# A change to a kernel

A Trainium2 kernel in raw Bass. Each change is traced through the code before it is run; then its result is given, and at the end why.

## The inputs

From the reference program:

~~~python
D_MODEL = 1024
BATCH = 1
SEQ = 512
DEPTH = 1
DEC_BATCH = 8
DEC_SEQ = 4
PAST_LEN = 512
PAGE_SIZE = 128
ATTN_W = D_MODEL // 2
POOL_W = D_MODEL - ATTN_W
HEAD_DIM = 64
QK_HEAD = 2 * HEAD_DIM
VAL_DIM = 2 * HEAD_DIM
N_HEADS = ATTN_W // VAL_DIM
QK_W = N_HEADS * QK_HEAD
POOL_WINDOWS = (2, 4, 8, 16)
N_POOL_GROUPS = len(POOL_WINDOWS)
POOL_GROUP_W = POOL_W // N_POOL_GROUPS
POOL_BUF = max(POOL_WINDOWS) - 1
IN_W = POOL_W + 2 * QK_W + N_HEADS * VAL_DIM
MIX_W = POOL_W + N_HEADS * VAL_DIM
N_EXPERTS = 32
TOP_K = 4
D_FF = D_MODEL
SWIGLU_LIMIT = 7.0
SWIGLU_ALPHA = 1.702
EXPERT_BLOCK = 128
Q_BLOCK = 128
RMS_EPS = 1e-6
NEG_INF = -1e30
kernel_name = 'hymba_pool_diffattn_moe_step'
_drawn_inputs = setup_inputs
def setup_inputs(seed: int = 0) -> dict:
    key = jax.random.key(seed)
    ks = jax.random.split(key, 26)
    f32 = jnp.float32
    n_pages = PAST_LEN // PAGE_SIZE
    n_used = DEC_BATCH * n_pages
    n_phys = n_used + max(1, n_used // 4)
    def nrm(k, shape, s):
        return jax.random.normal(k, shape, f32) * s
    page_table = jax.random.permutation(ks[5], n_phys)[:n_used].reshape(DEC_BATCH, n_pages).astype(jnp.int32)
    return {
        'x_prompt': nrm(ks[0], (BATCH, SEQ, D_MODEL), 1.0),
        'x_sample': nrm(ks[1], (DEC_BATCH, DEC_SEQ, D_MODEL), 1.0),
        'state_pool': nrm(ks[2], (DEPTH, DEC_BATCH, POOL_BUF, POOL_W), 1.0),
        'cache_k': nrm(ks[3], (DEPTH, n_phys, PAGE_SIZE, N_HEADS, QK_HEAD), 1.0),
        'cache_v': nrm(ks[4], (DEPTH, n_phys, PAGE_SIZE, N_HEADS, VAL_DIM), 1.0),
        'page_table': page_table,
        'norm1_g': 1.0 + nrm(ks[6], (DEPTH, D_MODEL), 0.02),
        'w_in': nrm(ks[7], (DEPTH, D_MODEL, IN_W), D_MODEL ** -0.5),
        'pool_w': nrm(ks[8], (DEPTH, N_POOL_GROUPS, POOL_GROUP_W, POOL_GROUP_W), POOL_GROUP_W ** -0.5),
        'pool_scale': 1.0 + nrm(ks[9], (DEPTH, POOL_W), 0.1),
        'lambda_q1': nrm(ks[10], (DEPTH, HEAD_DIM), 0.1),
        'lambda_k1': nrm(ks[11], (DEPTH, HEAD_DIM), 0.1),
        'lambda_q2': nrm(ks[12], (DEPTH, HEAD_DIM), 0.1),
        'lambda_k2': nrm(ks[13], (DEPTH, HEAD_DIM), 0.1),
        'subln_g': 1.0 + nrm(ks[14], (DEPTH, VAL_DIM), 0.02),
        'w_out': nrm(ks[15], (DEPTH, MIX_W, D_MODEL), MIX_W ** -0.5),
        'norm2_g': 1.0 + nrm(ks[16], (DEPTH, D_MODEL), 0.02),
        'router_w': nrm(ks[17], (DEPTH, D_MODEL, N_EXPERTS), D_MODEL ** -0.5),
        'router_b': nrm(ks[18], (DEPTH, N_EXPERTS), 0.01),
        'w1': nrm(ks[19], (DEPTH, N_EXPERTS, D_MODEL, 2 * D_FF), D_MODEL ** -0.5),
        'b1': nrm(ks[20], (DEPTH, N_EXPERTS, 2 * D_FF), 0.01),
        'w2': nrm(ks[21], (DEPTH, N_EXPERTS, D_FF, D_MODEL), D_FF ** -0.5),
        'b2': nrm(ks[22], (DEPTH, N_EXPERTS, D_MODEL), 0.01),
        'normf_g': 1.0 + nrm(ks[23], (D_MODEL,), 0.02),
    }
def setup_inputs(seed=0):
    import zlib
    import numpy as np
    out = dict(_drawn_inputs(seed))
    spreads = {}
    factors = {'lambda_q1': 3.948, 'b1': 8.0, 'b2': 8.0, 'normf_g': 2.903}
    for name, (base, spread) in spreads.items():
        noise = np.random.default_rng([zlib.crc32(name.encode()), seed]).standard_normal(out[name].shape)
        drawn = base * np.exp(spread * noise) if base else spread * noise
        out[name] = jnp.asarray(drawn.astype(out[name].dtype))
    for name, factor in factors.items():
        out[name] = (out[name] * factor).astype(out[name].dtype)
    return out
~~~

## The kernel

This version passes the check below. Parts that the changes do not touch are left out, as marked.

~~~python
import math
from contextlib import ExitStack
import numpy as np
import concourse.bass as bass
from concourse import mybir
ALU = mybir.AluOpType
ACT = mybir.ActivationFunctionType
F32 = mybir.dt.float32
F32R = mybir.dt.float32r
I32 = mybir.dt.int32
U32 = mybir.dt.uint32
AX = mybir.AxisListType.X
P = 128
D = 1024
# ... lines 15 to 19 left out
NT = len(TILES)
H = 4
HD = 64
PAST = 512
PAGES = 4
POOLW = 512
BUF = 15
NE = 32
TOPK = 4
KT = D // P
EPS = 1e-6
LAMBDA_INIT = 0.2
LIMIT = 7.0
GATED_TOP = 7.0 / (1.0 + math.exp(-1.702 * 7.0))
WINDOWS = (2, 4, 8, 16)
SLOPES = [2.0 ** (-8.0 * (h + 1) / H) for h in range(H)]
MASKED = 1e34
RAW, RING = 4, 4
CH = 2048
W1C, W2C = 8, 4
PER = W1C + W2C
PRO = 12
TABLE = NE + 3
SPARE = NE + 2
UNUSED = 65536.0
A_V, A_QT, A_KT, A_DIST = 0, 2560, 4736, 6912
A_KN, A_BAND, A_US = 8000, 10560, 12352
A_XN, A_SQ1 = 8000, 9024
A_P, A_A, A_AT, A_ON, A_SQ = 8000, 10048, 11072, 12096, 12608
A_S, A_PT = 10240, 11328
A_H, A_XG, A_OH = 0, 5120, 6144
A_ACT, A_G, A_SIG, A_L, A_Y, A_TMP = 7168, 8192, 9216, 10240, 11264, 12288
A_G2, A_H2T, A_SQ2, A_RW = 8192, 6144, 9216, 5120
A_RT, A_TRI, A_CUM = 5376, 5888, 10240
A_LAM, A_GSUB = 12864, 13120
ARENA = 13312
FINAL = (4, 0, 1, 2, 3)
SLOT_H = (0, 1, 3, 4, 2)
C_ID, C_IOTA = 0, 128
C_TOK = C_IOTA + 640
C_NEGM, C_M0, C_M1, C_SLOPE = C_TOK + 5, C_TOK + 6, C_TOK + 7, C_TOK + 8
C_EYE = C_TOK + 9
C_EPS = C_EYE + NE
NCONST = C_EPS + 1
def constants():
    c = np.zeros((P, NCONST), np.float32)
    p = np.arange(P)
    c[:, C_ID:C_ID + P] = np.eye(P)
    c[:, C_IOTA:C_IOTA + 640] = np.arange(640)
    c[:, C_TOK:C_TOK + 5] = p[:, None] + P * np.arange(5)
    c[:, C_NEGM] = np.where(p >= NE, -1, 0)
# ... lines 71 to 77 stand in the diff
    d[:, :512] = np.where(dist >= 0, dist, MASKED)
    q = p % NS
    d[:, 512:1024] = PAST + q[:, None] - np.arange(PAST)[None, :]
    for t in range(2):
        for i in range(P):
            b = 4 * t + i // 32
            for j in range(q[i] + 1):
                d[i, 1024 + 32 * t + NS * b + j] = q[i] - j
    band = np.zeros((P, 4, 3, P), np.float32)
    sband = np.zeros((P, 4, 2, 32), np.float32)
    t, s = np.arange(P)[None, :], p[:, None]
    for g, w in enumerate(WINDOWS):
        here = (t - s >= 0) & (t - s < w)
        band[:, g, 0] = here / np.minimum(w, t + 1.0) - (t == s)
        band[:, g, 1] = here / float(w) - (t == s)
        band[:, g, 2] = ((t + P - s) < w) / float(w)
        for b in range(NB):
            for n in range(NS):
                for j in range(BUF):
                    sband[b * BUF + j, g, 0, b * NS + n] = (BUF + n - j < w) / w
                for j in range(n + 1):
                    sband[b * NS + j, g, 1, b * NS + n] = (n - j < w) / w - (n == j)
    bands = np.concatenate([band.reshape(P, -1), sband.reshape(P, -1)], 1)
    tri = np.concatenate([p[:, None] < p[None, :], np.ones((P, P), bool)], 1).astype(np.float32)
    return {"c_misc": c, "c_dist": d, "c_band": bands, "c_tri": tri}
def units():
    out = []
    for c in range(8):
        if c in (2, 3):
            out += [(c, "q", hh, part) for hh in range(2) for part in range(2)]
        else:
            out += [(c, "u" if c < 2 else "k" if c < 6 else "v", t, 0) for t in range(NT)]
    return out
UNITS = units()
LAST_UNIT = [max(i for i, u in enumerate(UNITS) if u[0] == c) + 1 for c in range(8)]
def build(nc, a):
    x_in = [(a["x_prompt"].rearrange("b t d -> (b t) d"), 128 * t) for t in range(4)]
    x_in.append((a["x_sample"].rearrange("b t d -> (b t) d"), 0))
    w_in = a["w_in"][0].rearrange("(k p) n -> p k n", p=P)
    w_out = a["w_out"][0].rearrange("(k p) n -> p k n", p=P)
    h2_dram = nc.dram_tensor("h2_rows", [NTOK, D], F32).ap()
    y_dram = nc.dram_tensor("expert_rows", [NTOK * TOPK, D], F32).ap()
    with ExitStack() as ctx:
        def sb(name, shape, dt=F32):
            return ctx.enter_context(nc.sbuf_tensor(name, shape, dt))
        def sem(name):
            return ctx.enter_context(nc.semaphore(name))
        raw = sb("raw", [P, RAW, CH])
        hi = sb("hi", [P, RING, CH], F32R)
        lo = sb("lo", [P, RING, CH], F32R)
# ... lines 128 to 136 stand in the diff
        pt = sb("pt", [1, NB * PAGES], I32)
        top = sb("top", [P, 8])
        topi = sb("topi", [P, 8], U32)
        topf = sb("topf", [P, 4])
        gate = sb("gate", [P, NT, 4])
        rank = sb("rank", [P, NT, TABLE])
        vals = sb("vals", [P, NT, TABLE, 2])
        rank_c = sb("rank_c", [P, NT])
        vals_c = sb("vals_c", [P, NT, 2])
        unused = sb("unused", [P, 2])
        idx = sb("idx", [P, TABLE, 2], U32)
        idx_g = sb("idx_g", [P, 1], U32)
        idx_s = sb("idx_s", [P, 1], U32)
        cnt = sb("cnt", [1, NE + 8], I32)
        cntf = sb("cntf", [1, 8])
        ps = ctx.enter_context(nc.psum_tensor("ps", [P, 8, 512], F32))
        def A(at, *shape):
            n = int(np.prod(shape))
            v = ar[:, at:at + n]
            if len(shape) == 2:
                v = v.rearrange("p (a b) -> p a b", a=shape[0])
            if len(shape) == 3:
                v = v.rearrange("p (a b c) -> p a b c", a=shape[0], b=shape[1])
            return v
        ident = cst[:, C_ID:C_ID + P]
        lamv, gsub = A(A_LAM, 4 * HD), A(A_GSUB, P)
        slots = A(6784, P)
        rbias, lgt, sel, oh4, kv4 = A(A_RT, NE), A(A_RT + 32, NE), A(A_RT + 64, NT, NE), A(A_RT + 224, 4, NE), A(A_RT + 352, 4, NE)
        before = A(A_CUM, NT + 1, NE)
        tri, ones = A(A_TRI, P), A(A_TRI + P, P)
        iota = cst[:, C_IOTA:C_IOTA + 640]
        v_nat, q_t, k_t = A(A_V, NT, 512), A(A_QT, H, NTOK), A(A_KT, H, NTOK)
        dist, dist_s = A(A_DIST, 512), A(A_DIST + 512, 576)
        k_nat, u_smp = A(A_KN, NT, 512), A(A_US, 512)
        u_nat = raw[:, 3, :].rearrange("p (t n) -> p t n", t=4)
        band = A(A_BAND, 4, 3, P)
        sband = A(A_BAND + 1536, 4, 2, 32)
        x_buf = raw[:, 1, :].rearrange("p (a n) -> p a n", a=2)
        xn, g1 = [raw[:, 2, 0:D], A(A_XN, D)], raw[:, 2, D:2 * D]
        state, pw = raw[:, 1, 0:512], raw[:, 1, 512:1024].rearrange("p (g n) -> p g n", g=4)
        d_t = [raw[:, 1, 1024:1568], raw[:, 2, 0:544]]
        page = raw[:, 0:3, :].rearrange("p s (a n) -> p (s a) n", a=4)
        kt_s, q_blk = raw[:, 3, 0:1024].rearrange("p (a n) -> p a n", a=2), raw[:, 3, 1024:2048].rearrange("p (a n) -> p a n", a=32)
        pr = A(A_P, 4, 512)
        aa, at_sb = A(A_A, 2, 512), A(A_AT, 2, 512)
        o_nat, o_sq = A(A_ON, 512), A(A_SQ, 512)
        s_smp, p_t = A(A_S, 2, 544), A(A_PT, 2, 5, 64)
        p_cols = A(A_PT, 2 * 5 * 64 + 32)
        h_res, xg, onehot = A(A_H, NT, D), A(A_XG, D), A(A_OH, NT, P)
        act, glu, lin, y_sb = (A(v, D) for v in (A_ACT, A_G, A_L, A_Y))
        g2, h2_t, rw = A(A_G2, D), A(A_H2T, 2, D), A(A_RW, KT, NE)
        h2 = raw[:, 3, :].rearrange("p (a n) -> p a n", a=2)
        sq1, sq2 = A(A_SQ1, D), A(A_SQ2, D)
        eps = cst[:, C_EPS:C_EPS + 1]
        choices = [A(A_XG, 4 * D), A(A_XG + 4 * D, 4 * D)]
        choices += [y[:, i:i + 2, :].rearrange("p s n -> p (s n)").bitcast(F32) for y, i in ((hi, 0), (hi, 2), (lo, 0))]
        def y_fin(t):
            return raw[:, t // 2, D * (t % 2):D * (t % 2) + D]
# ... lines 195 to 211 left out
        s_bh, s_lam, s_lame = sem("bias_rounded"), sem("lambda_dots"), sem("lambda_exps")
# ... lines 213 to 263 left out
        def further_blocks(eng, body):
            most = eng.value_load(cnt[0:1, NE:NE + 1], min_val=0, max_val=NTOK)
            with eng.If(most > P):
                ran = eng.alloc_register("blocks_ran")
                eng.reg_mov(ran, 0)
                with eng.Fori(0, NE) as e:
                    many = eng.value_load(cnt[0:1, bass.ds(e, 1)], min_val=0, max_val=NTOK)
# ... lines 271 to 276 left out
        def _(sp):
# ... lines 278 to 289 left out
            sp.dma_start(g1, a["norm1_g"].to_broadcast([P, D])).then_inc(s_g1, 16)
            load_x(1)
            sp.dma_start(cst[:], a["c_misc"]).then_inc(s_g1, 16)
# ... lines 293 to 297 left out
            for half in range(2):
                rows = slice(NE * half, NE * half + NE)
                sp.dma_start(ar[rows, 0:2 * D], a["b1"][0]).then_inc(s_cst, 16)
                sp.dma_start(ar[rows, 2 * D:3 * D], a["b2"][0]).then_inc(s_cst, 16)
            for i, n in enumerate(("lambda_q1", "lambda_k1", "lambda_q2", "lambda_k2")):
                sp.dma_start(lamv[:, i * HD:(i + 1) * HD], a[n].to_broadcast([P, HD])).then_inc(s_cst, 16)
            sp.dma_start(gsub, a["subln_g"].to_broadcast([P, P])).then_inc(s_cst, 16)
# ... lines 305 to 307 left out
            sp.dma_start(ar[:, A_DIST:A_DIST + 1088], a["c_dist"]).then_inc(s_cst, 16)
            sp.dma_start(ar[:, A_BAND:A_BAND + 1792], a["c_band"]).then_inc(s_cst, 16)
# ... lines 310 to 317 left out
            def load_pages(cache, b, s):
# ... lines 319 to 324 left out
                for n in range(PAGES):
                    sp.dma_start(page[:, PAGES * (s % 3) + n, :],
                                 a[cache][0][bass.ds(number[b * PAGES + n], 1)].rearrange("a t h d -> (a t) (h d)")).then_inc(s_pg[s % 3], 16)
# ... lines 328 to 331 left out
            def load_expert(ck, j, e, k, second_half):
                if second_half:
                    src = a["w2"][0][bass.ds(e, 1), 256 * k:256 * k + 256, :].rearrange("a (k p) n -> p (a k) n", p=P)
                    dst = raw[:, ck.raw_slot(j), :].rearrange("p (k n) -> p k n", k=2)
                else:
                    src = a["w1"][0][bass.ds(e, 1), P * k:P * k + P, :].rearrange("a p n -> (a p) n")
                    dst = raw[:, ck.raw_slot(j), :]
                return sp.dma_start(dst, src).then_inc(s_raw[ck.raw_slot(j)], 16)
# ... lines 340 to 344 left out
                    sp.wait_ge(s_h2t, NT)
                    sp.wait_ge(s_h2d, 16 * NT)
                if j == 5:
                    sp.wait_ge(s_gat, 16)
                if j >= RAW:
                    sp.wait_ge(s_lo, PRO + j - RAW + 1)
                load_expert(start, j, 0, j, False)
            def body_loads(n):
                ck = Chunks(PRO + W1C, n)
                for j in range(PER):
                    sp.wait_ge(s_lo, ck.number(j) - RAW + 1)
                    if j < W1C:
                        load_expert(ck, j, n + 1, j, False)
                    else:
                        load_expert(ck, j, n, j - W1C, True)
            body_loads(0)
            with sp.Fori(1, NE - 1) as n:
                body_loads(n)
            tail = Chunks(PRO + W1C + PER * (NE - 1), 0)
            for j in range(W2C):
                sp.wait_ge(s_lo, tail.number(j) - RAW + 1)
                load_expert(tail, j, NE - 1, j, True)
            sp.wait_ge(s_tab, 3)
            def further(e, r, i):
                ck = Chunks(EXTRA, i)
                for j in range(PER):
                    sp.wait_ge(s_lo, ck.number(j) - RAW + 1)
                    load_expert(ck, j, e, j % W1C, j >= W1C)
                sp.wait_ge(s_sca, i * 16 + 16 * (NE + 1))
                sp.sem_inc(s_carry, 1)
            further_blocks(sp, further)
            sp.wait_ge(s_pc, PER * NE)
            sp.wait_ge(s_gat, 16 * (NE + 2))
            sp.wait_ge(s_sca, 16 * NE)
            sp.dma_start(raw[:, 3, 0:D], a["normf_g"].rearrange("(a n) -> a n", a=1).to_broadcast([P, D])).then_inc(s_gf, 16)
            y_rows = y_dram.rearrange("(t k) d -> t (k d)", k=TOPK)
            for t in FINAL:
                r, n = TILES[t]
                sp.dma_start(choices[t][0:n, :], y_rows[r:r + n, :]).then_inc(s_fy[t], 16)
            y_out = [(a["y_prompt"].rearrange("b t d -> (b t) d"), 128 * t) for t in range(4)] + [(a["y_sample"].rearrange("b t d -> (b t) d"), 0)]
            for p, t in enumerate(FINAL):
                n = TILES[t][1]
                if p < 3:
                    sp.wait_ge(s_fo, p + 1)
                else:
                    sp.wait_ge(s_fd, p - 2)
                dst, o = y_out[t]
                sp.dma_start(dst[o:o + n, :], y_fin(t)[0:n, :]).then_inc(s_out, 16)
            sp.wait_ge(s_out, 16 * NT)
            sp.wait_ge(s_outp, 16 * 5)
        @block.gpsimd
        def _(pool):
# ... lines 397 to 402 stand in the diff
            lin_bias = ar[0:2 * NE, 0:2 * D].rearrange("p (n two) -> p two n", two=2)[:, 1, :]
            pool.tensor_scalar(lin_bias, lin_bias, 1.0, None, ALU.add).then_inc(s_b1, 1)
            pool.wait_ge(s_ze, LAST_UNIT[1])
            pool.dma_start(a["new_pool_prompt"][0, 0], u_nat[P - BUF:P, 3, :]).then_inc(s_ust, 16)
            pool.dma_start(a["new_pool_sample"][0, :, BUF - NS:BUF, :], u_smp[0:32, :]).then_inc(s_ust, 16)
            pool.dma_start(a["new_pool_sample"][0, :, 0:BUF - NS, :], a["state_pool"][0, :, NS:BUF, :]).then_inc(s_outp, 16)
            def store(nat, prompt, sample):
                pool.dma_start(a[prompt][0, 0].rearrange("(t p) h d -> p t (h d)", p=P), nat[:, 0:4, :]).then_inc(s_outp, 16)
                pool.dma_start(a[sample][0].rearrange("b t h d -> (b t) (h d)"), nat[0:32, 4, :]).then_inc(s_outp, 16)
            pool.wait_ge(s_ze, LAST_UNIT[5])
            store(k_nat, "new_k_prompt", "new_k_sample")
            pool.wait_ge(s_ze, LAST_UNIT[7])
            store(v_nat, "new_v_prompt", "new_v_sample")
            pool.wait_ge(s_ust, 32)
            pool.wait_ge(s_po, 4)
            pool.memset(q_blk, 0.0).then_inc(s_qb, 1)
            pool.wait_ge(s_a, 16)
            pool.wait_ge(s_pv, 16)
            pool.wait_ge(s_ate, 16)
            pool.wait_ge(s_outp, 16 * 5)
            pool.memset(p_cols, 0.0).then_inc(s_pcz, 1)
            def reload_x(t, signal):
                src, r = x_in[t]
                n = TILES[t][1]
                pool.dma_start(h_res[0:n, SLOT_H[t], :], src[r:r + n, :]).then_inc(signal, 16)
            reload_x(0, s_xr[0])
            reload_x(1, s_xr[0])
            pool.wait_ge(s_qb, 2)
            pool.wait_ge(s_sss, NB * H)
            reload_x(2, s_xr[1])
            reload_x(3, s_xr[1])
            pool.dma_start(g2, a["norm2_g"].to_broadcast([P, D])).then_inc(s_late2, 16)
            pool.dma_start(rbias, a["router_b"].to_broadcast([P, NE])).then_inc(s_late2, 16)
            pool.dma_start(ar[:, A_TRI:A_TRI + 2 * P], a["c_tri"]).then_inc(s_late2, 16)
            pool.dma_start(rw, a["router_w"][0].rearrange("(k p) e -> p k e", p=P)).then_inc(s_late2, 16)
            pool.wait_ge(s_kp, 2 * NB * H)
            reload_x(4, s_xr[2])
            for t, (r, n) in enumerate(TILES):
                pool.wait_ge(s_h2, t + 1)
                if t:
                    pool.wait_ge(s_h2d, 16 * t)
                pool.dma_start(h2_dram[r:r + n, :], h2[0:n, t % 2, :]).then_inc(s_h2d, 16)
            pool.wait_ge(s_lge, NT)
            pool.wait_ge(s_tab, 3)
            pool.wait_ge(s_h2d, 16 * NT)
            def alone():
                pool.sem_inc(s_carry, 1)
            def make_onehot(m, column, rows, chain):
                if not isinstance(m, int) or m > 0:
                    pool.wait_ge(s_ix, m)
                alone()
                pool.tensor_copy(rank_c[:], rank[:, :, bass.ds(column, 1)].rearrange("p t a -> p (t a)")).then_inc(s_pool_c, 1)
                pool.tensor_copy(vals_c[:], vals[:, :, bass.ds(column, 1), :].rearrange("p t a b -> p t (a b)")).then_inc(s_pool_c, 1)
# ... lines 456 to 462 left out
            def gather(m, column, chain, before):
# ... lines 464 to 468 left out
                pool.tensor_copy(idx_g[:], idx[:, bass.ds(column, 1), 0]).then_inc(s_pool_c, 1)
                pool.wait_ge(s_pool_c, chain + 3)
                alone()
                pool.indirect_dma_start(out=xg, out_offset=None, in_=h2_dram,
                                        in_offset=bass.IndirectOffsetOnAxis(ap=idx_g[:, 0:1], axis=0),
                                        bounds_check=NTOK - 1, oob_is_err=False).then_inc(s_gat, 16)
            def scatter(m, column, chain):
# ... lines 476 to 478 left out
                pool.tensor_copy(idx_s[:], idx[:, bass.ds(column, 1), 1]).then_inc(s_pool_c, 1)
# ... lines 480 to 482 left out
                pool.indirect_dma_start(out=y_dram, out_offset=bass.IndirectOffsetOnAxis(ap=idx_s[:, 0:1], axis=0),
# ... lines 484 to 493 left out
                scatter(n - 1, n - 1, n * 4 + 9)
                make_onehot(n + 3, n + 3, iota[:, 0:P], n * 4 + 10)
                gather(n + 3, n + 3, n * 4 + 10, n + 3)
            scatter(NE - 2, NE - 2, 4 * NE + 5)
            scatter(NE - 1, NE - 1, 4 * NE + 6)
            def further(e, r, i):
                chain = i * 5 + (4 * NE + 8)
                pool.wait_ge(s_ix, i + (NE + 2))
                alone()
                pool.tensor_copy(slots, iota[:, bass.ds(r * P + P, P)]).then_inc(s_pool_c, 1)
                make_onehot(i + (NE + 2), e, slots, chain)
                gather(i + (NE + 2), SPARE, chain, i + (NE + 1))
                scatter(i + NE, SPARE, chain + 3)
                pool.wait_ge(s_sca, i * 16 + 16 * (NE + 1))
                pool.sem_inc(s_carry, 1)
            further_blocks(pool, further)
            pool.wait_ge(s_gf, 16)
            for p, t in enumerate(FINAL[0:3]):
                n = TILES[t][1]
                pool.wait_ge(s_fn, p + 1)
                pool.tensor_tensor(y_fin(t)[0:n, :], y_fin(t)[0:n, :], raw[0:n, 3, 0:D], ALU.mult).then_inc(s_fo, 1)
        @block.scalar
        def _(act_e):
            def gate_exp(t):
                n = TILES[t][1]
                act_e.wait_ge(s_gm, t + 1)
                act_e.activation(gate[0:n, t, :], top[0:n, 0:4], ACT.Exp, bias=st[0:n, 44:45], accum_out=st[0:n, 45:46]).then_inc(s_ge, 1)
            def split_hi(slot_raw, slot, loaded):
                act_e.wait_ge(s_raw[slot_raw], loaded)
                act_e.activation(hi[:, slot, :], raw[:, slot_raw, :], ACT.Copy).then_inc(s_hi, 1)
            def pro_hi(g):
                if g >= RING:
                    act_e.wait_ge(s_z, LAST_UNIT[g - RING])
                split_hi(0, g % RING, 16 * (g + 1))
            def norm1_sums(t):
                n = TILES[t][1]
                act_e.wait_ge(s_x[t % 2], 16 * (t // 2 + 1))
                act_e.activation(sq1[0:n, :], x_buf[0:n, t % 2, :], ACT.Square, accum_out=st[0:n, 2 + t:3 + t]).then_inc(s_ss, 1)
                act_e.wait_ge(s_ss, t + 1)
                act_e.activation(st[0:n, 8 + t:9 + t], st[0:n, 2 + t:3 + t], ACT.Sqrt, scale=1.0 / D, bias=eps[0:n]).then_inc(s_rt, 1)
            act_e.wait_ge(s_g1, 32)
            norm1_sums(0)
            for t, (_, n) in enumerate(TILES):
                if t + 1 < NT:
                    norm1_sums(t + 1)
                act_e.wait_ge(s_tp, t + 1)
                if t == 0:
                    act_e.wait_ge(s_pad, 1)
                src = ps[:, 2 * (t % 2):2 * (t % 2) + 2, :].rearrange("p b (k c) -> p (b k) c", c=P)[:, :, 0:n]
                act_e.activation(t_hi[:, :, P * t:P * t + n], src, ACT.Copy).then_inc(s_th, 1)
                if t in (0, 3):
# ... lines 545 to 551 stand in the diff
                act_e.wait_ge(s_bh, 2)
            for i, (c, kind, t, part) in enumerate(UNITS):
                if i in (1, 3):
                    pro_hi(2 + i // 2)
                if i == NT + 1:
                    biases()
                if i == 2 * NT:
                    lambda_exps()
                act_e.wait_ge(s_z, i + 1)
                bank = 4 + i % 4
                if kind == "q":
                    h = 2 * (c - 2) + t
                    n = NTOK // 2
                    act_e.activation(q_t[:, h, n * part:n * part + n], ps[:, bank, 0:n], ACT.Copy, scale=HD ** -0.5).then_inc(s_ze, 1)
                else:
                    n = TILES[t][1]
                    col = 256 * (c % 2)
                    dst = {"u": u_nat, "k": k_nat, "v": v_nat}[kind]
                    dst = u_smp[0:n, col:col + 256] if kind == "u" and t == 4 else dst[0:n, t, col:col + 256]
                    act_e.activation(dst, ps[0:n, bank, 0:256], ACT.Copy).then_inc(s_ze, 1)
                if i + 1 in LAST_UNIT:
                    pro_hi(LAST_UNIT.index(i + 1) + RING)
            def pool_diff(g):
                act_e.wait_ge(s_d, g + 1)
                if g >= 2:
                    act_e.wait_ge(s_po, g - 1)
                act_e.activation(d_t[g % 2][:, 0:512], ps[:, 2 * (g % 2), :], ACT.Copy)
                act_e.activation(d_t[g % 2][:, 512:544], ps[:, 2 * (g % 2) + 1, 0:32], ACT.Copy).then_inc(s_de, 1)
            def pool_hi(g):
                act_e.wait_ge(s_po, g + 1)
                b = 4 + 2 * (g % 2)
                act_e.activation(t_hi[:, g, 0:512], ps[:, b, :], ACT.Copy, scale=psc[:, g:g + 1])
                act_e.activation(t_hi[:, g, 512:544], ps[:, b + 1, 0:32], ACT.Copy, scale=psc[:, g:g + 1]).then_inc(s_ph, 1)
            act_e.wait_ge(s_late, 32)
            for g in range(4):
                pool_diff(g)
                if g >= 1:
                    pool_hi(g - 1)
            pool_hi(3)
            def o_root(i, n):
                act_e.wait_ge(s_os, i + 1)
                act_e.activation(st[0:n, 28:32], st[0:n, 28:32], ACT.Sqrt, scale=1.0 / P, bias=eps[0:n]).then_inc(s_or, 1)
            def o_hi(i):
                act_e.wait_ge(s_ot, i + 1)
                src = ps[:, 7, :].rearrange("p (h c) -> p h c", c=P)
                if i < 4:
                    act_e.activation(t_hi[:, 4:8, P * i:P * i + P], src, ACT.Copy).then_inc(s_oh_, 1)
                else:
                    act_e.activation(sample_cols(t_hi, i - 4), every_32(src), ACT.Copy).then_inc(s_oh_, 1)
            def weights_t(i):
                nk = P * (i // 4 + 1)
# ... lines 603 to 605 left out
                act_e.activation(at_sb[:, i % 2, 0:nk], ps[:, 4 + i % 2, 0:nk], ACT.Copy).then_inc(s_ate, 1)
# ... lines 607 to 625 left out
                act_e.activation(s_smp[:, t, :], s_smp[:, t, :], ACT.Exp, bias=st[:, 32 + t:33 + t], accum_out=st[:, 34 + t:35 + t]).then_inc(s_se, 1)
            for m in range(NB * H):
                act_e.wait_ge(s_kp, m + 1)
                if m >= 2:
                    act_e.wait_ge(s_sss, m - 1)
                act_e.activation(kt_s[:, m % 2, :], ps[:, m % 3, :], ACT.Copy).then_inc(s_kc, 1)
                if m == 5:
                    o_hi(3)
                if m == 20:
                    sample_exp(0)
            sample_exp(1)
            start = Chunks(PRO, 0)
            def norm2_sums(t):
                n = TILES[t][1]
                act_e.wait_ge(s_he, 4 * t + 4)
                act_e.activation(sq2[0:n, :], h_res[0:n, SLOT_H[t], :], ACT.Square, accum_out=st[0:n, 36 + t:37 + t]).then_inc(s_n2, 1)
                act_e.wait_ge(s_n2, t + 1)
                act_e.activation(st[0:n, 36 + t:37 + t], st[0:n, 36 + t:37 + t], ACT.Sqrt, scale=1.0 / D, bias=eps[0:n]).then_inc(s_r2, 1)
            def h2_out(t):
                n = TILES[t][1]
                act_e.wait_ge(s_h2t, t + 1)
                if t >= 2:
                    act_e.wait_ge(s_lg, t - 1)
                src = ps[:, 0:2, :].rearrange("p b (k c) -> p (b k) c", c=P)[:, :, 0:n]
                act_e.activation(h2_t[:, t % 2, :].rearrange("p (k c) -> p k c", c=P)[:, :, 0:n], src, ACT.Copy).then_inc(s_h2e, 1)
            o_root(4, P)
            norm2_sums(0)
            norm2_sums(1)
            o_hi(4)
            norm2_sums(2)
            h2_out(0)
            o_root(5, P)
            norm2_sums(3)
            o_hi(5)
            h2_out(1)
            gate_exp(0)
            h2_out(2)
            gate_exp(1)
            act_e.activation(st[:, 60:61], eps, ACT.Sqrt)
            norm2_sums(4)
            act_e.activation(st[:, 61:62], eps, ACT.Exp)
            h2_out(3)
            h2_out(4)
            gate_exp(2)
            gate_exp(3)
            gate_exp(4)
            def expert_hi(ck, j):
                act_e.wait_ge(s_pc, ck.number(j) - PRO - RING + 1)
                split_hi(ck.raw_slot(j), ck.slot(j), ck.loaded(j))
            def rows_hi(m, src_sem, done, dst):
                act_e.wait_ge(src_sem, m + 1)
# ... lines 677 to 683 stand in the diff
                act_e.wait_ge(s_pc, w1_done)
                if half == 0 and (not isinstance(m, int) or m > 0):
                    act_e.wait_ge(s_ac, m * 2)
                if half == 1:
                    act_e.wait_ge(s_l, m * 2 + 1)
                act_e.activation(glu[:, cols], src[:, 0, :], ACT.Gelu_apprx_sigmoid).then_inc(s_s, 1)
            def y_out(m, done):
                act_e.wait_ge(s_pc, done)
                if not isinstance(m, int) or m > 0:
                    act_e.wait_ge(s_sca, m * 16)
                act_e.activation(y_sb, ps[:, 4:6, :].rearrange("p b n -> p (b n)"), ACT.Copy).then_inc(s_ye, 1)
            act_e.wait_ge(s_w, 20)
            for j in range(RING):
                split_hi(start.raw_slot(j), start.slot(j), start.loaded(j))
            rows_hi(0, s_xt, s_xh, first_hi)
            selector(sel_w1, 0).then_inc(s_bs, 1)
            act_e.activation(st[:, 62:63], eps, ACT.Gelu_apprx_sigmoid)
            for j in range(RING, W1C):
                expert_hi(start, j)
                if j == 6:
                    rows_hi(1, s_xt, s_xh, x_hi)
            head = Chunks(PRO + W1C, 0)
            for j in range(3):
                expert_hi(head, j)
            gated(0, 0, W1C)
            gated(0, 1, W1C)
            expert_hi(head, 3)
            def body(n, j0=0):
                ck = Chunks(PRO + W1C, n)
                before_act = 6 if j0 == 4 else 4
                for j in range(j0, before_act):
                    expert_hi(ck, j)
                    if j == 2:
                        y_out(n - 1, ck.number(0) - PRO)
                rows_hi(n, s_at, s_ah, act_hi)
                selector(sel_w1, n + 1)
                selector(sel_w2, n).then_inc(s_bs, 1)
                for j in range(before_act, PER - 1):
                    expert_hi(ck, j)
                gated(n + 1, 0, ck.number(W1C) - PRO)
                gated(n + 1, 1, ck.number(W1C) - PRO)
                expert_hi(ck, PER - 1)
                rows_hi(n + 2, s_xt, s_xh, x_hi)
            body(0, 4)
            with act_e.Fori(1, NE - 1) as n:
                body(n)
            tail = Chunks(PRO + W1C + PER * (NE - 1), 0)
            for j in range(3):
                expert_hi(tail, j)
            y_out(NE - 2, tail.number(0) - PRO)
            rows_hi(NE - 1, s_at, s_ah, act_hi)
            selector(sel_w2, NE - 1).then_inc(s_bs, 1)
# ... lines 736 to 738 left out
            def further(e, r, i):
                ck = Chunks(EXTRA, i)
                rows_hi(i + (NE + 1), s_xt, s_xh, x_hi)
                selector(sel_w1, e)
                selector(sel_w2, e).then_inc(s_bs, 1)
# ... lines 744 to 746 left out
                gated(i + NE, 1, ck.number(W1C) - PRO)
                rows_hi(i + NE, s_at, s_ah, act_hi)
                for j in range(W1C, PER):
                    expert_hi(ck, j)
                y_out(i + NE, ck.number(PER) - PRO)
                act_e.wait_ge(s_sca, i * 16 + 16 * (NE + 1))
                act_e.sem_inc(s_carry, 1)
            further_blocks(act_e, further)
            def normalised(p):
                t = FINAL[p]
                n = TILES[t][1]
                act_e.wait_ge(s_fc, p + 1)
                act_e.activation(y_fin(t)[0:n, :], h_res[0:n, SLOT_H[t], :], ACT.Copy, scale=st[0:n, 50 + t:51 + t]).then_inc(s_fn, 1)
            for p, t in enumerate(FINAL):
                n = TILES[t][1]
                act_e.wait_ge(s_fs, p + 1)
                act_e.activation(raw[0:n, 3, D:2 * D], h_res[0:n, SLOT_H[t], :], ACT.Square, accum_out=st[0:n, 50 + t:51 + t]).then_inc(s_fr, 1)
                act_e.wait_ge(s_fr, 2 * p + 1)
                act_e.activation(st[0:n, 50 + t:51 + t], st[0:n, 50 + t:51 + t], ACT.Sqrt, scale=1.0 / D, bias=eps[0:n]).then_inc(s_fr, 1)
                if 1 <= p < 4:
                    normalised(p - 1)
        @block.vector
        def _(v):
            chain = [0]
            def link(ins):
                chain[0] += 1
                ins.then_inc(s_dve, 1)
                v.wait_ge(s_dve, chain[0])
            def split_lo(slot_raw, slot, hi_done):
                v.wait_ge(s_hi, hi_done)
                v.tensor_tensor(lo[:, slot, :], raw[:, slot_raw, :], hi[:, slot, :].bitcast(F32), ALU.subtract).then_inc(s_lo, 1)
            def pro_lo(g):
                split_lo(0, g % RING, g + 1)
            def norm1_rows(t):
                n = TILES[t][1]
                v.wait_ge(s_rt, t + 1)
                link(v.reciprocal(st[0:n, 2 + t:3 + t], st[0:n, 8 + t:9 + t]))
                if t >= 2:
                    v.wait_ge(s_tp, t - 1)
                v.scalar_tensor_tensor(out=xn[t % 2][0:n, :], in0=x_buf[0:n, t % 2, :], scalar=st[0:n, 2 + t:3 + t], in1=g1[0:n, :],
                                       op0=ALU.mult, op1=ALU.mult).then_inc(s_xn, 1)
            v.wait_ge(s_g1, 32)
            norm1_rows(0)
            for t, (_, n) in enumerate(TILES):
                if t + 1 < NT:
                    norm1_rows(t + 1)
                v.wait_ge(s_th, t + 1)
                src = ps[:, 2 * (t % 2):2 * (t % 2) + 2, :].rearrange("p b (k c) -> p (b k) c", c=P)[:, :, 0:n]
                v.tensor_tensor(t_lo[:, :, P * t:P * t + n], src, t_hi[:, :, P * t:P * t + n].bitcast(F32), ALU.subtract).then_inc(s_tl, 1)
                if t in (0, 3):
                    pro_lo(t // 3)
            pro_lo(2)
# ... lines 799 to 805 stand in the diff
            v.tensor_reduce(st[:, 14:16], lv[:, :, 0, :], AX, ALU.add).then_inc(s_lam, 1)
            pro_lo(4)
            v.wait_ge(s_lame, 1)
            link(v.tensor_tensor(neglam, st[:, 17:18], st[:, 16:17], ALU.subtract))
            link(v.tensor_scalar(neglam, neglam, LAMBDA_INIT, None, ALU.subtract))
            link(v.tensor_scalar(st[:, 18:19], cst[:, C_M1:C_M1 + 1], neglam, cst[:, C_M0:C_M0 + 1], ALU.mult, ALU.add))
            link(v.tensor_scalar(gsub, gsub, 1.0 - LAMBDA_INIT, None, ALU.mult))
            def k_out(hp):
                v.wait_ge(s_kt, hp + 1)
                for hh in range(2):
                    v.tensor_copy(k_t[:, 2 * hp + hh, 0:512], ps[:, 2 * hh, :])
                    last = v.tensor_copy(k_t[:, 2 * hp + hh, 512:544], ps[:, 2 * hh + 1, 0:32])
                last.then_inc(s_kte, 1)
            for g in range(RING + 1, 10):
                pro_lo(g)
            k_out(0)
            pro_lo(10)
            k_out(1)
            pro_lo(11)
            for g in range(4):
                v.wait_ge(s_ph, g + 1)
                b = 4 + 2 * (g % 2)
                v.scalar_tensor_tensor(out=t_lo[:, g, 0:512], in0=ps[:, b, :], scalar=psc[:, g:g + 1],
                                       in1=t_hi[:, g, 0:512].bitcast(F32), op0=ALU.mult, op1=ALU.subtract)
                v.scalar_tensor_tensor(out=t_lo[:, g, 512:544], in0=ps[:, b + 1, 0:32], scalar=psc[:, g:g + 1],
                                       in1=t_hi[:, g, 512:544].bitcast(F32), op0=ALU.mult, op1=ALU.subtract).then_inc(s_pl, 1)
            def o_squares(i):
                if i > 0:
                    v.wait_ge(s_ot, i)
                v.tensor_copy(o_nat, ps[:, 6, :]).then_inc(s_oc, 1)
                v.wait_ge(s_oc, i + 1)
                link(v.tensor_tensor(o_sq, o_nat, o_nat, ALU.mult))
                v.tensor_reduce(st[:, 28:32], o_sq.rearrange("p (h c) -> p h c", c=P), AX, ALU.add).then_inc(s_os, 1)
            def o_norm(i):
                ov = o_nat.rearrange("p (h c) -> p h c", c=P)
                v.wait_ge(s_or, i + 1)
                link(v.reciprocal(st[:, 28:32], st[:, 28:32]))
                link(v.tensor_tensor(ov, ov, st[:, 28:32].unsqueeze(2).to_broadcast([P, 4, P]), ALU.mult))
                v.tensor_tensor(ov, ov, gsub.unsqueeze(1).to_broadcast([P, 4, P]), ALU.mult).then_inc(s_on, 1)
            def o_lo(i):
                v.wait_ge(s_oh_, i + 1)
                src = ps[:, 7, :].rearrange("p (h c) -> p h c", c=P)
                if i < 4:
                    v.tensor_tensor(t_lo[:, 4:8, P * i:P * i + P], src, t_hi[:, 4:8, P * i:P * i + P].bitcast(F32), ALU.subtract).then_inc(s_ol, 1)
                else:
                    v.tensor_tensor(sample_cols(t_lo, i - 4), every_32(src), sample_cols(t_hi, i - 4).bitcast(F32), ALU.subtract).then_inc(s_ol, 1)
            def bias_max(i):
                qt, h = i // 4, i % 4
                nk = P * (qt + 1)
                v.wait_ge(s_sc, i + 1)
                p2 = 2 * (i % 2)
# ... lines 857 to 874 left out
            def sample_queries():
                v.wait_ge(s_qb, 1)
                for h in range(H):
                    for c in range(2):
                        rows = slice(HD * c, HD * c + HD)
                        dst = q_blk.rearrange("p (b h) n -> p b h n", h=H)[rows, :, h, 8 * h + 4 * c:8 * h + 4 * c + 4]
                        last = v.tensor_copy(dst, q_t[rows, h, 512:544].rearrange("p (b q) -> p b q", q=NS))
# ... lines 882 to 903 left out
            def sample_softmax(t):
                v.wait_ge(s_sss, 16 * (t + 1))
                v.scalar_tensor_tensor(out=s_smp[:, t, 0:512], in0=dist_s[:, 0:512], scalar=cst[:, C_SLOPE:C_SLOPE + 1],
                                       in1=ps[:, 4 + t, :], op0=ALU.mult, op1=ALU.add)
                link(v.scalar_tensor_tensor(out=s_smp[:, t, 512:544], in0=dist_s[:, 512 + 32 * t:544 + 32 * t], scalar=cst[:, C_SLOPE:C_SLOPE + 1],
# ... lines 909 to 926 left out
            def residual(t, chunks=range(4)):
                n = TILES[t][1]
                v.wait_ge(s_xr[t // 2], 16 if t == 4 else 32)
                for c in chunks:
                    i = 4 * t + c
                    v.wait_ge(s_w, i + 1)
                    dst = h_res[0:n, SLOT_H[t], 256 * c:256 * c + 256]
                    v.tensor_tensor(dst, ps[0:n, 3 + i % 2, 0:256], dst, ALU.add).then_inc(s_he, 1)
# ... lines 935 to 943 left out
            def choose(t):
# ... lines 945 to 954 left out
                link(v.tensor_tensor(oh4[0:n], iota[0:n, 0:NE].unsqueeze(1).to_broadcast([n, 4, NE]),
                                     topf[0:n].unsqueeze(2).to_broadcast([n, 4, NE]), ALU.is_equal))
                link(v.tensor_reduce(sel[0:n, t, :], oh4[0:n].rearrange("p k e -> p e k"), AX, ALU.add))
                v.tensor_tensor(before[:, t + 1, :], before[:, t, :], sel[:, t, :], ALU.add).then_inc(s_cum, 1)
                link(v.tensor_tensor(kv4[0:n], oh4[0:n], iota[0:n, 0:4].unsqueeze(2).to_broadcast([n, 4, NE]), ALU.mult))
                link(v.tensor_reduce(vals[0:n, t, 0:NE, 1], kv4[0:n].rearrange("p k e -> p e k"), AX, ALU.add))
                link(v.tensor_scalar(topf[0:n, 0:1], cst[0:n, C_TOK + t:C_TOK + t + 1], 4.0, 1.0, ALU.mult, ALU.add))
                v.tensor_scalar(vals[0:n, t, 0:NE, 1], vals[0:n, t, 0:NE, 1], topf[0:n, 0:1], None, ALU.add)
                link(v.tensor_scalar(vals[0:n, t, 0:NE, 0], ones[0:n, 0:NE], cst[0:n, C_TOK + t:C_TOK + t + 1], None, ALU.add))
# ... lines 964 to 1008 left out
            def indices(m, column, link_at):
# ... lines 1010 to 1012 left out
                v.scalar_tensor_tensor(out=idx[:, bass.ds(column, 1), :].rearrange("p a b -> p (a b)"), in0=ps[:, 6, 0:2], scalar=-1.0, in1=unused[:],
                                       op0=ALU.add, op1=ALU.add).then_inc(s_ixe, 1)
            def rows_lo(m, hi_sem, done, dst, dst_hi):
                v.wait_ge(hi_sem, m + 1)
                src = ps[:, 6:8, :].rearrange("p b (k c) -> p (b k) c", c=P)
                v.tensor_tensor(dst, src, dst_hi.bitcast(F32), ALU.subtract).then_inc(done, 1)
# ... lines 1019 to 1040 left out
            v.tensor_tensor(onehot, iota[:, 0:P].unsqueeze(1).to_broadcast([P, NT, P]),
                            rank[:, :, 0:1].to_broadcast([P, NT, P]), ALU.is_equal).then_inc(s_ohd, 1)
# ... lines 1043 to 1108 left out
            for p, t in enumerate(FINAL):
# ... lines 1110 to 1114 left out
                if p >= 3:
                    v.wait_ge(s_fc, p + 1)
                    v.wait_ge(s_gf, 16)
                    v.scalar_tensor_tensor(out=y_fin(t)[0:n, :], in0=h_res[0:n, SLOT_H[t], :], scalar=st[0:n, 50 + t:51 + t],
                                           in1=raw[0:n, 3, 0:D], op0=ALU.mult, op1=ALU.mult).then_inc(s_fd, 1)
        @block.tensor
        def _(pe):
# ... lines 1122 to 1359 left out
            def expert_chunk(ck, j, lhs, k, banks, first_k, bias):
# ... lines 1361 to 1370 left out
                if bias is not None:
                    pick, col = bias
                    for b in range(banks):
                        last = pe.matmul(ps[:, base_bank + b, :], pick[:], bias_r[:, col + 512 * b:col + 512 * b + 512], start=False, stop=True)
                last.then_inc(s_pc, 1)
            def w1(ck, j, m, selected, rows_ready, rows=(x_hi, x_lo)):
# ... lines 1377 to 1383 left out
                expert_chunk(ck, j, rows, j, 4, j == 0, (sel_w1, 0) if j == W1C - 1 else None)
            def w2(ck, j, m, selected):
# ... lines 1386 to 1392 left out
                expert_chunk(ck, j, (act_hi, act_lo), k, 2, k == 0, (sel_w2, 2 * D) if k == W2C - 1 else None)
# ... lines 1394 to 1443 left out
_OUTS = [
    ("y_prompt", (1, SEQ, D)), ("y_sample", (NB, NS, D)),
# ... lines 1446 to 1454 left out
def kernel(**inputs):
    import concourse.bacc as bacc
    from concourse.bass_utils import run_bass_kernel_spmd as run
    arrays = {n: np.ascontiguousarray(v) for n, v in inputs.items()}
# ... lines 1459 to 1463 left out
~~~

## The check

Each version is built for the chip and then run in the instruction-level simulator with its race detector on. The run must end, and the outputs must be finite and agree with the reference within bounds. A version can fail by a data race, a semaphore race, a deadlock, NaN or inf, wrong values, a read of memory that it has not written, or a refusal by the build. The simulator fills memory that was never written with NaN and refuses most reads of bytes that still belong to an earlier tile.

## Change 1, to the kernel above

~~~diff
--- before.py
+++ after.py
@@ -71,7 +71,7 @@
     second = (p // NS) % 2
     c[:, C_M0], c[:, C_M1] = 1 - second, second
     c[:, C_SLOPE] = [-SLOPES[(i // 8) % H] for i in p]
-    c[:, C_EYE:C_EYE + NE] = (p[:, None] % NE) == np.arange(NE)
+    c[:, C_EYE:C_EYE + NE] = ((p[:, None] % NE) == np.arange(NE)) & (p[:, None] < 2 * NE)
     c[:, C_EPS] = EPS
     d = np.full((P, 512 + 576), MASKED, np.float32)
     dist = p[:, None] - np.arange(512)[None, :] + 384
@@ -128,9 +128,9 @@
         t_hi = sb("t_hi", [P, KT, 640], F32R)
         t_lo = sb("t_lo", [P, KT, 640], F32R)
         ar = sb("arena", [P, ARENA])
-        bias_r = sb("bias_r", [2 * NE, 3 * D], F32R)
-        sel_w1 = sb("sel_w1", [2 * NE, P], F32R)
-        sel_w2 = sb("sel_w2", [2 * NE, P], F32R)
+        bias_r = sb("bias_r", [P, 3 * D], F32R)
+        sel_w1 = sb("sel_w1", [P, P], F32R)
+        sel_w2 = sb("sel_w2", [P, P], F32R)
         cst = sb("cst", [P, NCONST])
         st = sb("stats", [P, 64])
         psc = sb("psc", [P, 4])
@@ -397,6 +397,7 @@
             pool.memset(t_hi[:, :, NTOK:640].bitcast(F32), 0.0)
             pool.memset(t_lo[:, :, NTOK:640].bitcast(F32), 0.0)
             pool.memset(gate[:], 0.0)
+            pool.memset(bias_r[:].bitcast(F32), 0.0)
             pool.memset(rank[:], -1.0)
             pool.memset(vals[:], 0.0).then_inc(s_pad, 1)
             pool.wait_ge(s_cst, 16 * 13)
@@ -545,7 +546,7 @@
                     pro_hi(t // 3)
             def biases():
                 act_e.wait_ge(s_b1, 1)
-                act_e.activation(bias_r[:], ar[0:2 * NE, 0:3 * D], ACT.Copy).then_inc(s_bh, 1)
+                act_e.activation(bias_r[0:2 * NE], ar[0:2 * NE, 0:3 * D], ACT.Copy).then_inc(s_bh, 1)
             def lambda_exps():
                 act_e.wait_ge(s_lam, 1)
                 act_e.activation(st[:, 16:18], st[:, 14:16], ACT.Exp).then_inc(s_lame, 1)
@@ -677,7 +678,7 @@
                 src = ps[:, 6:8, :].rearrange("p b (k c) -> p (b k) c", c=P)
                 act_e.activation(dst, src, ACT.Copy).then_inc(done, 1)
             def selector(dst, e):
-                return act_e.activation(dst[:], cst[0:2 * NE, bass.ds(C_EYE + e, 1)].to_broadcast([2 * NE, P]), ACT.Copy)
+                return act_e.activation(dst[:], cst[:, bass.ds(C_EYE + e, 1)].to_broadcast([P, P]), ACT.Copy)
             def gated(m, half, w1_done):
                 cols = slice(512 * half, 512 * half + 512)
                 src = ps[:, 2 * half:2 * half + 2, :].rearrange("p b (n two) -> p two (b n)", two=2)
@@ -799,7 +800,7 @@
             pro_lo(3)
             v.wait_ge(s_cst, 16 * 13)
             v.wait_ge(s_bh, 1)
-            v.scalar_tensor_tensor(out=bias_r[:], in0=bias_r[:].bitcast(F32), scalar=cst[0:2 * NE, C_NEGM:C_NEGM + 1],
+            v.scalar_tensor_tensor(out=bias_r[0:2 * NE], in0=bias_r[0:2 * NE].bitcast(F32), scalar=cst[0:2 * NE, C_NEGM:C_NEGM + 1],
                                    in1=ar[0:2 * NE, 0:3 * D], op0=ALU.mult, op1=ALU.add).then_inc(s_bh, 1)
             lv = lamv.rearrange("p (a b n) -> p a b n", a=2, b=2)
             link(v.tensor_tensor(lv[:, :, 0, :], lv[:, :, 0, :], lv[:, :, 1, :], ALU.mult))
~~~

### Trace

1. The diff, hunk by hunk.
 - `constants()`: column block `C_EYE:C_EYE+NE` is ANDed with `p < 64`, so rows 64 to 127 become 0.
 - Allocations: `bias_r`, `sel_w1` and `sel_w2` go from 64 to 128 partitions; the free sizes stay 3072, 128 and 128.
 - Pool: new `pool.memset(bias_r[:].bitcast(F32), 0.0)` between the memsets of `gate` and `rank`.
 - ACT `biases()`: the output becomes `bias_r[0:2 * NE]`.
 - ACT `selector()`: the source becomes all 128 rows of `cst`, the output all 128 rows of `sel_w*`.
 - DVE: `scalar_tensor_tensor` takes `bias_r[0:2 * NE]` as output and in0.
 - Not edited but affected: the PE matmul with `pick[:]` and `bias_r[:, ...]` now contracts over 128 rows.

2. The constant. `(p[:, None] % NE) == np.arange(NE)` is bool of shape (128, 32), and `p[:, None] < 2 * NE` is bool of shape (128, 1). The parentheses keep `&` between two bools, and the result broadcasts to (128, 32). For e = 0 the ones are at p = 0 and 32; without the new term also at 64 and 96. For e = 31 they are at 31 and 63. `NCONST` and the column offsets do not move. The only printed reader of this block is `selector`; rows below 64 hold what they held.

3. Space. Do the doubled partitions cost bytes? A tile with fewer partitions still has its bytes reserved on all 128, so `bias_r` takes 12288 bytes per partition either way and each selector 512. Growth is 0 bytes, so no sum is needed.

4. The new memset as an operand. It is a GpSimd write to SBUF, which is legal, of 3072 four-byte elements per partition starting at partition 0. The view `.bitcast(F32)` of an F32R tensor is the form of `pool.memset(t_hi[:, :, NTOK:640].bitcast(F32), 0.0)` two lines earlier. Zero has the same bits in rounded and unrounded form, so no value issue arises from writing it through F32.

5. Does the memset race with ACT's rounding write to rows 0 to 63? The memset carries no increment of its own. The Pool order is memset `bias_r`, memset `rank`, memset `vals` with `.then_inc(s_pad, 1)`, then `pool.wait_ge(s_cst, 16 * 13)`, then the `lin_bias` add with `.then_inc(s_b1, 1)`. By the Trainium skill's GPSIMD Engine Reference, each Q7 core starts an instruction after finishing its share of the one before, and an instruction completes only when all eight cores signal. When memset `vals`, over 128 partitions, completes, every core has therefore finished its 16 partitions of `bias_r`. The warning there concerns a Pool instruction reading another core's partitions; none of these memsets reads anything.
 On ACT, the loop over `TILES` runs `act_e.wait_ge(s_pad, 1)` at t = 0. `biases()` is called at i = NT + 1 = 6 in the later loop over `UNITS`, after that wait, and itself waits for `s_b1` at 1. The write to rows 0 to 63 therefore follows the zeroing, and the zeros cannot land on top of the rounded biases.

6. The chain of `s_bh`. ACT writes hi biases to rows 0 to 63 and raises it to 1. DVE waits for 1, then writes `bias_r[0:64]` from in0 `bias_r[0:64]`, the scalar `cst[0:64, C_NEGM]` and in1 `ar[0:64, 0:3072]`. All four shapes cover 64 rows, and all operands start at partition 0, quadrant 0, so the Vector engine's two-quadrant hang does not arise. For p < 32 the scalar is 0 and the row becomes the full bias; for p from 32 to 63 it is -1 and the row becomes bias minus hi. The out view is F32R, so rounding happens as it did. `s_bh` reaches 2. The single-slice indexing `bias_r[0:2 * NE]` on a two-dimensional tensor has the form of `topf[0:n]` in `choose`. Increments and thresholds are unaltered, so this chain neither stalls nor becomes ambiguous.

7. `selector`. The source is `cst[:, bass.ds(C_EYE + e, 1)]`, a [128, 1] column broadcast to [128, 128]; the output is `dst[:]`, also [128, 128]. Who writes `cst` rows 64 to 127? `sp.dma_start(cst[:], a["c_misc"])` loads all 128 rows, with 16 on `s_g1`; ACT ran `act_e.wait_ge(s_g1, 32)` at its start, and the two `s_g1` DMAs add up to exactly 32. First trip e = 0: rows 0 and 32 all ones, the rest zero. Middle trip, n = 15: `selector(sel_w1, 16)` gives rows 16 and 48. Last, e = 31: rows 31 and 63; the column is C_EYE + 31, which lies before C_EPS. Rows 64 to 127 are written as zeros every time, so nothing there stays unwritten.

8. The matmul. `pe.matmul(ps[:, base_bank + b, :], pick[:], bias_r[:, col + 512 * b: ...], start=False, stop=True)`. Stationary is [128 rows, 128 columns], moving [128 rows, 512 columns], output [128, 512], one bank. Contraction dims agree at 128. Largest column: w2 uses col = 2048 and b = 1, ending at 3072, the tensor's end; w1 uses b up to 3, ending at 2048. The row group becomes the full array, with start partitions 0 and 0, which is legal.
 Value: the extra 64 rows contribute 0 * 0. Could 0 * NaN appear? Only if rows 64 to 127 of `bias_r` were unwritten; step 4's memset covers all of `bias_r`, and no later printed line writes those rows. `start=False` and the output footprint are the same, so the accumulation bits see nothing different.

9. Is PE ordered after the Pool memset for rows 64 to 127? The memset precedes `s_pad`; ACT waits for `s_pad`, later for `s_bh` at 2 inside `lambda_exps`, and only afterwards issues `selector(...).then_inc(s_bs, 1)`. PE's own waits on the selector sit in lines left out of `w1` and `w2`; those lines are not altered, and the selector's completion is what signals PE. That path also carries the memset, through ACT's wait on `s_pad`.

10. Rewriting a selector while PE reads it. The new output rows 64 to 127 are written by the same instruction and read by the same matmul as rows 0 to 63, so whichever waits order the lower half order the upper. In `body(n)`, the two selectors follow `rows_hi(n, s_at, ...)`, as before; no wait was removed.

11. Could the longer Pool preamble cause a stall? The memset waits on nothing, and `s_pad` still goes to 1 once. ACT's t = 0 wait merely comes later, and no Pool step before it depends on ACT. No cycle arises.

12. Weighing: no fault was found. The riskiest new access is PE's read of `bias_r` rows 64 to 127, closed by the Pool memset ahead of `.then_inc(s_pad, 1)` together with `act_e.wait_ge(s_pad, 1)` before `biases()` and every selector. The added products are exact zeros, so the outputs should be unaffected. The forecast is that the version passes.

Verdict before the run: it passes the check (chance of passing: 94 in 100).

### Result

The version passed the check. It also gave the right result on a Trainium2 chip.

## Why change 1 passed

A near version failed with a data race:

~~~text
RaceCondition: Serialization hazard (Pool instruction with Q7 core 4 writing SBUF partitions 64-79 then Pool instruction with Q7 core 0 writing SBUF partitions 64-79): the earlier instruction is Pool instruction #7 and engine Pool is only synchronized with Pool instructions through #4 when the current instruction issues; two Q7 cores both reading, or both writing, the same 16 SBUF partitions at the same time can corrupt data and hang the Pool engine (seen on trn2 hardware). Make the Pool engine wait for the earlier instruction's completion before it issues the current one.
Earlier instruction:
I-935 :  PL Memset out=[dt.float32@gate_set:[[20, 128], [1, 20]]] mode=Const constant=0 
[cut]
~~~

From that version to this one:

~~~diff
--- before.py
+++ after.py
@@ -398,5 +398,5 @@
             pool.memset(t_lo[:, :, NTOK:640].bitcast(F32), 0.0)
             pool.memset(gate[:], 0.0)
-            pool.memset(bias_r[2 * NE:P, :].bitcast(F32), 0.0)
+            pool.memset(bias_r[:].bitcast(F32), 0.0)
             pool.memset(rank[:], -1.0)
             pool.memset(vals[:], 0.0).then_inc(s_pad, 1)
~~~

The easiest place to break was the added Pool memset, because it sits among other Pool memsets with no wait between them. `pool.memset(bias_r[:].bitcast(F32), 0.0)` starts at partition 0, as do `pool.memset(gate[:], 0.0)` before it and `pool.memset(rank[:], -1.0)` after it. Each Q7 core therefore keeps the same 16 partitions in all three, and each core runs its own shares in order.

The near version wrote `bias_r[2 * NE:P, :]`, whose start is partition 64. Cores count from the start partition, so core 0 wrote 64-79 there, while core 4 wrote 64-79 in the earlier memset. The message names that pair of cores. The printed earlier instruction, with pattern `[[20, 128], [1, 20]]`, fits `gate` (5 times 4 columns). The later instruction is cut; it is likely the `bias_r` memset. The rule, from the message, is that two cores writing the same 16 partitions unsynchronised are a hazard, even in different bytes.

The zeros also have to precede the rounded biases. Memset `vals` carries `.then_inc(s_pad, 1)`, ACT waits for `s_pad`, and only then writes `bias_r[0:2 * NE]`. Rows 64 to 127 thus hold zeros when the 128-row matmul reads them, under selector rows that `C_EYE` makes zero.

The trace in hindsight. The forecast was right. No step that bears on the verdict is false; step 4 only miscounts, since the `t_hi` memset it cites stands three lines above the new one and the `t_lo` memset two. Step 5 decided the order of the zeroing before ACT's write, through `s_pad`, and step 4 noted "starting at partition 0" without drawing its consequence. The hazard between neighbouring memsets was considered only as a stale read: "none of these memsets reads anything". Two cores writing one 16-partition group was not tested, so the reason the near version failed is missing, and step 12 names PE's read as the riskiest access instead. Step 9 rests on left-out waits in `w1` and `w2`, and step 10 on unseen waits for the lower half; the run found no race in either. The chip run also gave the right result.

To carry over. When a Pool memset is added beside other Pool instructions without a wait, compare their start partitions: a write that starts at 64 beside a write that starts at 0 and also covers those partitions puts different Q7 cores on the same 16 partitions, even where the bytes are disjoint.
